# A change to a kernel

A Trainium2 kernel in raw Bass. Each change is traced through the code before it is run; then its result is given, and at the end why.

## The inputs

From the reference program:

~~~python
D_MODEL = 1024
BATCH = 1
SEQ = 512
DEPTH = 2
HEAD_DIM = 64
ROT_DIM = HEAD_DIM // 4
ROPE_THETA = 500000.0
NORM_EPS = 1e-6
Q_BLOCK = 128
D_FF = 2816
SB_HEADS = 4
NSA_HEADS = 8
NSA_GROUPS = 2
NSA_HPG = NSA_HEADS // NSA_GROUPS
NSA_CMP_LEN = 32
NSA_CMP_STRIDE = 16
NSA_CMP_HIDDEN = 2 * HEAD_DIM
NSA_SEL_LEN = 64
NSA_SEL_N = 16
NSA_WINDOW = 512
NSA_FORCED_SCORE = 1.0e4
DSA_HEADS = 4
DSA_IDX_HEADS = 8
DSA_IDX_DIM = 32
DSA_IDX_ROT = DSA_IDX_DIM // 4
DSA_TOPK = 256
SB_W = SB_HEADS * HEAD_DIM
NSA_QW = NSA_HEADS * HEAD_DIM
NSA_KVW = NSA_GROUPS * HEAD_DIM
DSA_QW = DSA_HEADS * HEAD_DIM
IN_WIDTHS = (SB_W, SB_W, SB_W,
             NSA_QW, NSA_KVW, NSA_KVW, NSA_KVW, NSA_KVW, NSA_KVW, NSA_KVW, 3 * NSA_HEADS,
             DSA_QW, HEAD_DIM, HEAD_DIM, DSA_IDX_HEADS * DSA_IDX_DIM, DSA_IDX_DIM, DSA_IDX_HEADS)
D_IN = sum(IN_WIDTHS)
DEPTH_2 = 1
HEADS_PER_GROUP = 8
DILATED_GROUPS = ((128, 1), (512, 4), (2048, 16))
N_GROUPS = len(DILATED_GROUPS)
def setup_inputs(seed=0):
    out = dict(first_inputs(seed))
    for name, value in second_inputs(seed + 1).items():
        if name != "x":
            out[name + "_2"] = value
    return out
def setup_inputs(seed=0):
    import zlib
    import numpy as np
    out = dict(_drawn_inputs(seed))
    spreads = {}
    factors = {'ffn1_norm': 2.922,
     'nsa_q_norm': 8.0,
     'nsa_k_norm': 8.0,
     'dsa_q_norm': 8.0,
     'dsa_k_norm': 8.0,
     'ffn2_norm': 4.012,
     'b_glu_2': 24.033,
     'b_conv_ln_2': 24.805,
     'rel_bias_table_2': 8.0,
     'g_pre_mix_2': 8.0,
     'b_dw_2': 31.689,
     'g_conv_ln_2': 8.0,
     'b_conv_out_2': 37.349,
     'g_post_mix_2': 8.0,
     'g_pre_ffn_2': 7.27,
     'g_post_ffn_2': 8.0}
    for name, (base, spread) in spreads.items():
        noise = np.random.default_rng([zlib.crc32(name.encode()), seed]).standard_normal(out[name].shape)
        drawn = base * np.exp(spread * noise) if base else spread * noise
        out[name] = jnp.asarray(drawn.astype(out[name].dtype))
    for name, factor in factors.items():
        out[name] = (out[name] * factor).astype(out[name].dtype)
    return out
~~~

## The kernel

This version passes the check below. Parts that the changes do not touch are left out, as marked.

~~~python
import math
from contextlib import ExitStack
import numpy as np
import concourse.bass as bass
from concourse import mybir
P = 128
F32 = mybir.dt.float32
F32R = mybir.dt.float32r
ALU = mybir.AluOpType
ACT = mybir.ActivationFunctionType
AX = mybir.AxisListType
D, S, L = 1024, 512, 2
KD = D // P
TB = S // P
DFF = 2816
FT = DFF // P
EPS = 1e-6
LN_EPS = 1e-5
NEG = -1e30
# ... lines 20 to 25 stand in the diff
IDX_D = 32
GATE = 2 * HD
SMALL = GATE + 24 + 8
QS = HD ** -0.5
NG, NH2, CW = 3, 8, 31
CU = S + CW - 1
# ... lines 32 to 36 left out
class Place:
    def __init__(self, nc, start):
        self.nc, self.at, self.most = nc, start, start
    def tensor(self, name, cols, dtype=F32):
        t = self.nc.alloc_sbuf_tensor_at(name, [P, cols], dtype, offset=self.at)
        self.at += -(-cols * 4 // 32) * 32
        assert self.at <= 229368, (name, self.at)
        return t
# ... lines 45 to 58 stand in the diff
    eps_col = fixed.tensor("eps_col", 2)
    val = [fixed.tensor(f"val{i}", S) for i in range(2)]
    sq = [fixed.tensor(f"sq{i}", S) for i in range(2)]
# ... lines 62 to 72 left out
    mix = Place(nc, arena)
    o_t = mix.tensor("o_t", KD * S)
    rs_full = mix.tensor("rstd_full", S)
    part3 = Place(nc, mix.at)
    o_hi = part3.tensor("o_hi", KD * S, F32R)
# ... lines 78 to 83 stand in the diff
    v_nat = mix.tensor("v_nat", TB * 512)
    small = mix.tensor("small", TB * SMALL)
    sb_t = mix.tensor("sb_t", 4 * S)
# ... lines 87 to 93 left out
    zn = [part1.tensor(f"zn{i}", 512) for i in range(TB)]
# ... lines 95 to 97 left out
    hid = [part1.tensor(f"hid{i}", NC if i < 2 else P) for i in range(4)]
    part2 = Place(nc, mix.at)
    sb_z = part2.tensor("sb_z", 1280)
    sb_a = part2.tensor("sb_a", 1280)
# ... lines 102 to 121 stand in the diff
        return gn[:, 1280 + kv * HD:1280 + (kv + 1) * HD]
    def pe_t(q):
        return gn[:, 1408 + q * STRIDE:1408 + (q + 1) * STRIDE]
    def const(n, cols=[0]):
# ... lines 126 to 141 left out
    merge = Place(nc, blk.at)
# ... lines 143 to 157 left out
    bias_t = [blk.tensor(f"bias_t{i}", 1280) for i in range(2)]
    neg_m3 = blk.tensor("neg_m3", 8)
# ... lines 160 to 165 stand in the diff
        return b2[:, B2[name][0] + i:B2[name][0] + i + 1]
    def tile(t, k, n=S):
        return t[:, k * n:(k + 1) * n]
    bank = [nc.alloc_psum_tensor(f"bank{i}", [P, S], F32) for i in range(8)]
# ... lines 170 to 173 left out
    raw_full = [sem(f"raw_full{s}") for s in range(SLOTS)]
    unit_hi, unit_lo, unit_used = sem("unit_hi_done"), sem("unit_lo_done"), sem("unit_used")
# ... lines 176 to 178 left out
    bias_made, bias_stored = sem("bias_made"), sem("bias_stored")
    bias_in = [sem(f"bias_in{i}") for i in range(2)]
# ... lines 181 to 188 stand in the diff
    nums = [v.num for v in s.values()]
    assert nums == list(range(nums[0], nums[0] + len(nums)))
    phase_sems = range(nums[0], nums[-1] + 1)
    def fence(e, f):
        e.drain().then_inc(arrived, 1)
        if e is nc.gpsimd:
            e.wait_ge(arrived, 4 * f + 4)
            e.sem_inc(passed, 1)
# ... lines 197 to 200 left out
    def split_hi(act, r, u):
        act.wait_ge(raw_full[u % SLOTS], 16 * (r + u // SLOTS + 1))
        if not isinstance(r, int) or r * SLOTS + u >= SLOTS:
            act.wait_ge(unit_used, SLOTS * r + u - (SLOTS - 1) + 1)
        nc.scalar.activation(w_hi[u % SLOTS][:], raw[u % SLOTS][:], ACT.Copy).then_inc(unit_hi, 1)
    def split_lo(dve, r, u):
        dve.wait_ge(unit_hi, SLOTS * r + u + 1)
        nc.vector.tensor_tensor(w_lo[u % SLOTS][:], raw[u % SLOTS][:], w_hi[u % SLOTS][:].bitcast(F32),
                                ALU.subtract).then_inc(unit_lo, 1)
    def three(out_ap, w_h, w_l, r_h, r_l, first, last):
        nc.tensor.matmul(out_ap, w_h, r_h, start=first, stop=False)
        nc.tensor.matmul(out_ap, w_h, r_l, start=False, stop=False)
        return nc.tensor.matmul(out_ap, w_l, r_h, start=False, stop=last)
    def unit_product(pe, r, u, dst, hi, lo, k0=0, n=8, first=True, last=True, late=None, each=None):
        pe.wait_ge(unit_lo, SLOTS * r + u + 1)
        for k in range(n):
            w = slice(k * P, (k + 1) * P)
            if late is not None and k == n - 1:
                pe.wait_ge(late, n)
            if each is not None:
                pe.wait_ge(each, k + 1)
            mm = three(dst, w_hi[u % SLOTS][:, w], w_lo[u % SLOTS][:, w], tile(hi, k0 + k), tile(lo, k0 + k),
                       first and k == 0, last and k == n - 1)
        mm.then_inc(unit_used, 1)
# ... lines 225 to 260 left out
        nc.scalar.activation(hk, xk, ACT.Copy, scale=gain).then_inc(s["h_hi"], 1)
# ... lines 262 to 293 left out
        rd = r + FT // 2
# ... lines 295 to 314 left out
        rd = r + FT // 2
# ... lines 316 to 330 left out
    def ffn_dve(dve, f, r, g=None, last=False):
# ... lines 332 to 334 left out
        nc.vector.tensor_copy(rs_ffn[:], bank[6][:]).then_inc(s["rs_out"], 1)
# ... lines 336 to 345 left out
                        nc.vector.tensor_tensor(silu[t][:], bank[t][:], rs_ffn[:], ALU.mult).then_inc(s["gate"], 1)
# ... lines 347 to 349 left out
                nc.vector.tensor_tensor(val[t][:], silu[t][:], bank[2 + t][:], ALU.mult).then_inc(s["up"], 1)
# ... lines 351 to 356 left out
        rd = r + FT // 2
        def down(i, final=False):
            for t in range(4):
# ... lines 360 to 366 left out
                else:
                    ins = nc.vector.scalar_tensor_tensor(out=x[:, a], in0=bank[4 + t % 2][:], scalar=0.5, in1=x[:, a],
# ... lines 369 to 389 left out
    def natural_unit(pe, r, u, banks, k0, nk, cols, first, last):
# ... lines 391 to 397 left out
        mm.then_inc(unit_used, 1)
    def transposes(pe, c, b):
        pe.wait_ge(s["roped"], 4 * c + b + 1)
        for j in range(4):
            mm = nc.tensor.transpose(bank[chunk_banks(c)[b]][:, j * P:(j + 1) * P], zn[b][:, j * P:(j + 1) * P], ident)
# ... lines 403 to 408 stand in the diff
        sum_pe(pe)
        for u in range(1, 6):
            unit_product(pe, r, u, bank[u][:], h_hi, h_lo)
# ... lines 412 to 435 left out
        for u in range(24, 32):
            kv, part = (u - 24) // 4, (u - 24) % 4
            pe.wait_ge(unit_lo, SLOTS * r + u + 1)
            pe.sem_inc(passed, 1)
            for i in range(8):
                pos, q = 8 * (part % 2) + i, 2 * kv + part // 2
                w = slice(i * P, (i + 1) * P)
                for xs, ws in ((xc_hi, w_hi), (xc_lo, w_hi), (xc_hi, w_lo)):
                    for g in range(G):
                        half = slice(64 * g, 64 * g + 64)
                        blocks = xs[q][half, :].rearrange("p (c l) -> p c l", l=STRIDE)[:, part // 2:part // 2 + NC, pos]
                        mm = nc.tensor.matmul(bank[[6, 7, 0, 1][2 * kv + g]][0:NC, 0:P], blocks, ws[u % SLOTS][half, w],
                                              start=(part == 0 and i == 0 and xs is xc_hi and ws is w_hi),
                                              stop=(part == 3 and i == 7 and ws is w_lo))
            mm.then_inc(unit_used, 1)
            for cb in TURN_AFTER.get(u, ()):
# ... lines 452 to 457 stand in the diff
                for g in range(G):
                    mm = nc.tensor.transpose(bank[5 - kv][:, g * NC:(g + 1) * NC], zn[2 * kv + g][0:NC, 0:P], ident[0:NC, 0:NC])
                mm.then_inc(s["hid_tr"], 1)
            if u == 29:
                pe.wait_ge(s["hid"], 2)
# ... lines 463 to 478 stand in the diff
        for u in range(32):
            def out_t(c, b):
                act.wait_ge(s["turned"], 4 * c + b + 1)
                src = bank[chunk_banks(c)[b]][:, 0:512].rearrange("p (j t) -> p j t", j=4)
                dst = heads_t[:, 4 * c * S:4 * (c + 1) * S].rearrange("p (j t) -> p j t", j=4)[:, :, b * P:(b + 1) * P]
                for lo, hi, scale in {0: ((0, 4, QS),), 1: ((0, 2, 1.0), (2, 4, QS)), 2: ((0, 4, 1.0),)}[c]:
                    a = nc.scalar.activation(dst[:, lo:hi, :], src[:, lo:hi, :], ACT.Copy, scale=scale)
                a.then_inc(s["t_out"], 1)
            for c in range(3):
# ... lines 488 to 494 stand in the diff
                act.wait_ge(s["x_val"], q + 1)
                act.wait_ge(s["pad"], 1)
                nc.scalar.activation(xc_hi[q][:, 0:S], val[q % 2][:], ACT.Copy).then_inc(s["x_hi"], 1)
            if u == 9:
                act.wait_ge(s["stat_rs"], 1)
                act.wait_ge(unit_used, SLOTS * r + u + 1 + 1)
# ... lines 501 to 530 left out
            if u in (28, 31):
                kv = 0 if u == 28 else 1
# ... lines 533 to 536 left out
            if u in (29, 31):
                kv = 0 if u == 29 else 1
                act.wait_ge(s["hid_tr"], kv + 1)
                for g in range(G):
                    n = 1 if kv == 0 else 4
                    nc.scalar.activation(hid[2 * kv + g][:, 0:n * NC].rearrange("p (n c) -> p n c", n=n),
                                         bank[5 - kv][:, g * NC:(g + 1) * NC].unsqueeze(1).to_broadcast([P, n, NC]), ACT.Copy).then_inc(s["hid"], 1)
        act.wait_ge(s["vcb_zero"], 1)
        act.wait_ge(s["cmp_mm"], 1)
        for h in range(4):
            rows = slice(32 * h, 32 * h + 32)
# ... lines 548 to 553 stand in the diff
        def link(ins):
            steps[0] += 1
            ins.then_inc(s["dve_step"], 1)
            dve.wait_ge(s["dve_step"], steps[0])
        stats_dve(dve, 0)
        nc.vector.tensor_copy(rs_full[:], bank[6][:]).then_inc(s["rs_out"], 1)
        dve.wait_ge(s["rs_out"], 1)
# ... lines 561 to 580 left out
        def normalise(q, z, rows, n, gain, cos, sin):
            b = q % 4 if q < 12 else 0
            p = rows.stop
            dve.wait_ge(s["head_std"], q + 1)
            link(nc.vector.reciprocal(hrs[rows, 0:n], hstd[rows, b * 8:b * 8 + n]))
            zv = z[rows, 0:n * HD].rearrange("p (h d) -> p h d", d=HD)
            link(nc.vector.tensor_tensor(zv, zv, hrs[rows, 0:n].unsqueeze(2).to_broadcast([p, n, HD]), ALU.mult))
            link(nc.vector.tensor_tensor(z[rows, 0:n * HD], z[rows, 0:n * HD], gain, ALU.mult))
# ... lines 589 to 595 stand in the diff
                if q == 0:
                    dve.wait_ge(s["mixer_in"], 32)
                    for t in xc_hi + xc_lo:
                        z = nc.vector.memset(t[:, S:S + STRIDE].bitcast(F32), 0.0)
                    z.then_inc(s["pad"], 1)
                if q >= 2:
                    dve.wait_ge(s["x_lo"], q - 1)
# ... lines 603 to 636 left out
    JOBS, BATCHES = 20, 5
# ... lines 638 to 646 left out
        bt = j // 4
# ... lines 648 to 655 left out
    def place(b, bt, c=0):
        return JOBS * b + 4 * bt + c
    LAG = 2
    def tile_of(q):
        n, kb = divmod(q - 5, 4)
        return (n, kb) if 0 <= n < BATCHES * TB and kb <= n // BATCHES else None
    def tile_no(n, kb):
        b, bt = divmod(n, BATCHES)
# ... lines 664 to 671 left out
        return next((g for g in GROUPS if q == 4 * last_batch(*g) + 5), None)
# ... lines 673 to 675 left out
        return next((g for g in GROUPS if q == 4 * last_batch(*g) + 5 + g[0] + LAG + 1), None)
# ... lines 677 to 679 left out
        b, at = divmod(q, JOBS)
# ... lines 681 to 693 left out
        return bank[2 + ring_no[use] % 3]
# ... lines 695 to 702 stand in the diff
                pe.wait_ge(s["ring_out"], ring_no[use] - 2)
            return ring_bank(use)
        def scores(a):
            b, bt, c, half, query, key, need = job(a)
            if b == 0:
                pe.wait_ge(s["split_lo"], need)
            if a >= 2:
# ... lines 710 to 718 stand in the diff
            for c in range(4):
                mm = nc.tensor.transpose(dst[:, c * P:(c + 1) * P], prob[n % 2][:, c * S + kb * P:c * S + (kb + 1) * P], ident)
            mm.then_inc(s["ring_in"], 1)
        def values(n, kb):
# ... lines 723 to 730 stand in the diff
                rows = slice(64 * h, 64 * h + 64)
                if bt < 4:
                    v0 = kb * 512 + SB_H * HD + (bt // 2) * P + h * HD
                    v, cols, probs = v_nat[:, v0:v0 + HD], slice((bt % 2) * 256, (bt % 2) * 256 + 256), p_t[:, h * 256:h * 256 + 256]
                else:
                    v, cols = small[:, kb * SMALL:kb * SMALL + HD], slice(0, 256)
                    probs = p_t[:].rearrange("p (i h t) -> p h i t", i=2, h=2)[:, h]
                mm = nc.tensor.matmul(dst[rows, cols], v, probs, start=(kb == 0 and bt in (0, 2, 4)), stop=(kb == b), skip_group_check=True)
            mm.then_inc(s["job_pv"], 1)
        def spread_weights(b, k):
            pe.wait_ge(s["coef"], group_no(b, k) + 1)
            dst = ring(("spread", b, k))
# ... lines 743 to 752 left out
        def compressed(b):
            if b == 0:
                pe.wait_ge(s["split_lo"], 10)
            dst = [ring(("compressed", b, g)) for g in range(G)]
            for h in range(4):
                query = slice(h * S + b * P, h * S + (b + 1) * P)
                for p, (q, k) in enumerate(((qk_hi, kc_hi), (qk_hi, kc_lo), (qk_lo, kc_hi))):
                    for g in range(G):
                        half = slice(64 * g, 64 * g + 64)
# ... lines 762 to 777 left out
        def stick(h, slot):
            half = slice(64 * (h % 2), 64 * (h % 2) + 64)
# ... lines 780 to 790 left out
            if slot in SUM_MADE:
# ... lines 792 to 801 left out
                mm.then_inc(s["sb_c"], 1)
            if slot == PV_SLOT:
                pe.wait_ge(s["sb_w"], h + 1)
                for j in range(TB):
                    n = S - j * P
# ... lines 807 to 820 stand in the diff
                compressed(b)
# ... lines 822 to 827 left out
            if b < TB:
# ... lines 829 to 835 stand in the diff
                act.wait_ge(s["sb_zm"], 3 * (h + 1))
                nc.scalar.activation(sb_a[:], sb_z[:], ACT.Abs).then_inc(s["sb_abs"], 1)
                act.wait_ge(s["sb_abs"], h + 1)
                nc.scalar.activation(sb_a[:], sb_a[:], ACT.Exp, scale=-1.0).then_inc(s["sb_e"], 1)
            elif slot == LN_SLOT:
                act.wait_ge(s["sb_e"], h + 1)
                nc.scalar.activation(sb_a[:], sb_a[:], ACT.Ln, bias=one_col).then_inc(s["sb_ln"], 1)
            elif slot == W_SLOT:
                act.wait_ge(s["sb_d"], 3 * (h + 1))
                nc.scalar.activation(sb_z[:], sb_z[:], ACT.Exp).then_inc(s["sb_w"], 1)
            elif slot == OUT_SLOT:
                act.wait_ge(s["sb_o"], h + 1)
                rows = slice(64 * (h % 2), 64 * (h % 2) + 64)
                nc.scalar.activation(o_t[rows, (h // 2) * S:(h // 2 + 1) * S], bank[6][rows, :], ACT.Copy).then_inc(s["sb_out"], 1)
        def arrives(use):
# ... lines 851 to 860 stand in the diff
                act.wait_ge(s["job_red"], q)
                if (q - 1) % 4 == 0 and n >= 2:
                    act.wait_ge(s["ring_in"], ring_no["turn", n - 2, (n - 2) // BATCHES] + 1)
                nc.scalar.activation(prob[n % 2][:, c * S:c * S + w], neg_s[(q - 1) % 2][:, 0:w], ACT.Exp, scale=-1.0,
                                     bias=neg_m[:, m:m + 1], accum_out=den[:, m:m + 1]).then_inc(s["job_exp"], 1)
# ... lines 866 to 891 left out
            if spread(q):
                g, w = group_no(*spread(q)), 512 if spread(q)[1] < 2 else 256
                src = arrives(("spread", *spread(q)))
                if g >= 2:
                    act.wait_ge(s["o_out"], g - 1)
                nc.scalar.activation(spread_c[g % 2][:, 0:w], src[:, 0:w], ACT.Copy).then_inc(s["ring_out"], 1)
            if b < TB and at == CMP_EXP:
                act.wait_ge(s["cmp_sub"], b + 1)
# ... lines 900 to 905 stand in the diff
        for b in range(TB):
            for k in range(2):
                g = 2 * b + k
                pool.wait_ge(s["ring_out"], ring_no["compressed out", b, 0] + 1)
                pool.wait_ge(s["o_part"], g + 1)
                if k == 1:
# ... lines 912 to 918 stand in the diff
            steps[0] += 1
            ins.then_inc(s["dve_step"], 1)
            dve.wait_ge(s["dve_step"], steps[0])
        sm = small[:].rearrange("p (b c) -> p b c", b=TB)
        def stick(h, slot):
            if slot in Z_READ:
# ... lines 925 to 928 left out
                for j in STICK_BLOCKS[i]:
# ... lines 930 to 932 left out
                    ins = nc.vector.tensor_tensor(sb_z[:, at:at + P], bank[6][:, src:src + P], mask_strict, ALU.add)
# ... lines 934 to 942 left out
                nc.vector.tensor_tensor(sb_z[:, at:at + n], sb_z[:, at:at + n], bank[6][:, 0:n], ALU.subtract).then_inc(s["sb_d"], 1)
# ... lines 944 to 967 left out
            nc.vector.tensor_tensor(cp, cp, cmp_m[:, 8:16].unsqueeze(2).to_broadcast([P, 8, NC]), ALU.mult).then_inc(s["cmp_scaled"], 1)
        def weigh(b, k):
# ... lines 970 to 972 left out
            if k < 2:
                link(ins)
                for e in range(2):
                    c4 = coef[:, m + 4 * e:m + 4 * e + 4].rearrange("p (g h) -> p g h", g=G)
                    gates = gate_of(b)[:, 1 + k, :].rearrange("p (g h) -> p g h", g=G)[:, :, 2 * e:2 * e + 2]
                    ins = nc.vector.tensor_tensor(c4, c4, gates, ALU.mult)
# ... lines 979 to 981 left out
            dve.wait_ge(s["job_pv"], tile_no(last_batch(b, k), b) + 1)
# ... lines 983 to 987 left out
                nc.vector.tensor_tensor(part_o[:], o_bank_of(b, k)[:], spread_c[g % 2][:], ALU.mult).then_inc(s["o_part"], 1)
                dve.wait_ge(s["o_part"], p + 1)
                dve.sem_inc(s["o_out"], 1)
# ... lines 991 to 993 left out
        def reduce(a):
# ... lines 995 to 1000 left out
            nc.vector.tensor_tensor_reduce(out=neg_s[a % 2][:, 0:n], in0=bank[a % 2][:, 0:n], in1=mask, scale=-1.0, scalar=3e38,
                                           op0=ALU.add, op1=ALU.min, accum_out=neg_m[:, m:m + 1]).then_inc(s["job_red"], 1)
            if b > 0 and j < 16:
                src = index_s if j == 0 else picked
                if j == 0:
                    dve.wait_ge(s["idx_acc"], 8 * b)
                link(nc.vector.max(top8[:, 0:8], src[:, 0:n]))
# ... lines 1008 to 1022 stand in the diff
                weigh(*weighted(q))
# ... lines 1024 to 1026 left out
                compressed_shift(b)
            if b < TB and at == CMP_SCALE:
# ... lines 1029 to 1069 stand in the diff
                act.wait_ge(s["x_new"], 4 * i + t + 3)
                act.wait_ge(s["ssq_add"], 4 * i + t + 1)
                a = bass.ds(4 * i * S + t * S, S)
                nc.scalar.activation(sq[t % 2][:], x[:, a], ACT.Square).then_inc(s["sq"], 1)
                scaled_hi(act, x[:, a], h_hi[:, a], gains[:, bass.ds(gn_col + 4 * i + t, 1)])
# ... lines 1075 to 1110 stand in the diff
                dve.wait_ge(unit_used, SLOTS * (rd + i) + t + 1 + 1)
                a = bass.ds(4 * i * S + t * S, S)
                nc.vector.tensor_tensor(x[:, a], x[:, a], bank[6 + t % 2][:], ALU.add).then_inc(s["x_new"], 1)
                scaled_lo(dve, x[:, a], h_hi[:, a], h_lo[:, a], gains[:, bass.ds(gn_col + 4 * i + t, 1)], 4 * i + t + 1)
# ... lines 1115 to 1249 left out
                    nc.scalar.activation(tile(h_hi, k), val[k % 2][:], ACT.Copy).then_inc(s["h_hi"], 1)
# ... lines 1251 to 1301 left out
        nc.vector.tensor_copy(ssq[:], bank[6][:]).then_inc(s["rs_out"], 1)
# ... lines 1303 to 1311 left out
            nc.vector.tensor_tensor(tile(h_lo, k), val[k % 2][:], tile(h_hi, k).bitcast(F32), ALU.subtract).then_inc(s["h_lo"], 1)
        taps = [(c, k) for c in range(KD) for k in range(CW)]
        at = [0]
# ... lines 1315 to 1373 left out
                nc.vector.tensor_reduce(neg_m2[:, n:n + 1], neg_m3[:, 0:3], AX.X, ALU.min).then_inc(s["job_red"], 1)
# ... lines 1375 to 1444 left out
            nc.scalar.activation(tile(o_hi2, t), bank[t % 2][:], ACT.Copy).then_inc(s["o_hi"], 1)
# ... lines 1446 to 1496 left out
        dve.sem_inc(s["branches"], 1)
# ... lines 1498 to 1500 left out
            nc.vector.tensor_tensor(tile(o_lo2, t), bank[t % 2][:], tile(o_hi2, t).bitcast(F32), ALU.subtract).then_inc(s["o_lo"], 1)
# ... lines 1502 to 1533 left out
                nc.vector.tensor_tensor(m_lo2[:, a], val[t % 2][:], m_hi2[:, a].bitcast(F32), ALU.subtract).then_inc(s["m_lo"], 1)
# ... lines 1535 to 1573 left out
    with nc.Block() as block:
# ... lines 1575 to 1596 left out
        def _(pe):
            pe.sem_inc(unit_used, 1)
            bias_rows_pe(pe)
            with pe.Fori(0, L) as l:
# ... lines 1601 to 1608 stand in the diff
            ffn_pe(pe, F2 + 2, R2 + 22, post=True)
        @block.scalar
        def _(act):
# ... lines 1612 to 1622 left out
            for u in range(1, AHEAD):
                split_hi(act, 0, u)
            with act.Fori(0, L) as l:
# ... lines 1626 to 1633 stand in the diff
            ffn_act(act, F2 + 2, R2 + 22, last=True)
        @block.vector
        def _(dve):
# ... lines 1637 to 1651 left out
            dve.wait_ge(consts_loaded, 16)
            with dve.Fori(0, L) as l:
# ... lines 1654 to 1661 stand in the diff
            ffn_dve(dve, F2 + 2, R2 + 22, last=True)
# ... lines 1663 to 1679 left out
def whole_units(w):
    return column_tiles(w).reshape(-1, P, UNIT)
# ... lines 1682 to 1698 left out
def mixer_units(a, l):
    w, parts, at = a["w_in"][l], {}, 0
# ... lines 1701 to 1706 left out
    turned = np.concatenate([parts[n] for n in ("nkc", "nvc", "sb_q", "sb_k")], 1)
    values = np.concatenate([parts[n] for n in ("sb_v", "nvs", "nvw")], 1)
    heads = np.concatenate([nq] + [parts[n] for n in ("nks", "nkw", "dq", "dk", "dk", "iq", "ik", "ik", "ik", "ik")], 1)
    small = np.concatenate([parts[n] for n in ("dv", "dv", "gate", "iw")], 1)
# ... lines 1711 to 1719 stand in the diff
    aw = NG * NH2 * HD
# ... lines 1721 to 1726 left out
    merge = np.stack([whole_units(ga), whole_units(gc), whole_units(a["w_conv_out_2"][0])], 1).reshape(-1, P, UNIT)
# ... lines 1728 to 1741 left out
def mixer_constants():
# ... lines 1743 to 1747 left out
    tables = [by_block(x) for x in (*rope_table(t, 16), *rope_table(t, 8))]
# ... lines 1749 to 1796 left out
~~~

## The check

Each version is built for the chip and then run in the instruction-level simulator with its race detector on. The run must end, and the outputs must be finite and agree with the reference within bounds. A version can fail by a data race, a semaphore race, a deadlock, NaN or inf, wrong values, a read of memory that it has not written, or a refusal by the build. The simulator fills memory that was never written with NaN and refuses most reads of bytes that still belong to an earlier tile. The race detector takes semaphore waits and drains, with what follows from them, as order. Queue order serves between TensorE's matmuls and transposes, except in the row-tile case below; on another engine it does not order a compute instruction's write after an earlier compute instruction's read, whatever the distance. It also counts as data races, when nothing orders them, two engines on one PSUM bank and 32-partition quadrant, reads included; two matmuls from different row tiles of one tiling mode into one bank and quadrant; and two Pool instructions in which different Q7 cores both read or both write the same 16 partitions, the cores being counted from each operand's start partition. A wait on an engine's compute instruction covers its earlier compute instructions. Most reads of SBUF or PSUM bytes last written under another tensor's name are refused, padding included.

## Change 1, to the kernel above

~~~diff
--- before.py
+++ after.py
@@ -20,6 +20,7 @@
 UNIT = 8 * P
 SLOTS = 4
 AHEAD = 3
+GATE_UNITS, GATE_SLOTS = 16, 2
 FFN_UNITS = 2 * FT + KD * 3
 HD, G, SB_H = 64, 2, 4
 STRIDE, NC = 16, 32
@@ -45,14 +46,18 @@
 def program(nc, A, out, layers=L, dumps=()):
     n_units = A["units"].shape[0]
     fixed = Place(nc, 16512)
+    x_at = fixed.at
     x = fixed.tensor("x", KD * S)
     h_hi_at = fixed.at
     h_hi = fixed.tensor("h_hi", KD * S, F32R)
     h_lo = fixed.tensor("h_lo", KD * S, F32R)
     raw = [fixed.tensor(f"unit_raw{s}", UNIT) for s in range(SLOTS)]
-    w_hi_at = fixed.at
-    w_hi = [fixed.tensor(f"unit_hi{s}", UNIT, F32R) for s in range(SLOTS)]
-    w_lo = [fixed.tensor(f"unit_lo{s}", UNIT, F32R) for s in range(SLOTS)]
+    w_hi, w_lo = [], []
+    for i in range(SLOTS):
+        if i == GATE_SLOTS:
+            w_idle_at = fixed.at
+        w_hi.append(fixed.tensor(f"unit_hi{i}", UNIT, F32R))
+        w_lo.append(fixed.tensor(f"unit_lo{i}", UNIT, F32R))
     cst = fixed.tensor("constants", A["constants"].shape[1])
     gains = fixed.tensor("gains", A["gains"].shape[1])
     tiny = fixed.tensor("norm_small", 8)
@@ -78,6 +83,7 @@
     o_lo = part3.tensor("o_lo", KD * S, F32R)
     m_hi = part3.tensor("m_hi", KD * S, F32R)
     m_lo = part3.tensor("m_lo", KD * S, F32R)
+    mc_at = mix.at
     mc = mix.tensor("mixer_constants", A["mixer_constants"].shape[1])
     heads_at = mix.at
     heads_t = mix.tensor("heads_t", 12 * S)
@@ -102,20 +108,25 @@
     relu, neg_s, index_s = val, sq, ssq
     prob = [part2.tensor(f"prob{i}", 4 * S) for i in range(2)]
     prob_t = [part2.tensor(f"prob_t{i}", S) for i in range(3)]
-    idle = Place(nc, w_hi_at)
-    qk_hi = idle.tensor("qk_hi", 9 * S, F32R)
+    idle = Place(nc, w_idle_at)
+    qk_hi = nc.alloc_sbuf_tensor_at("qk_hi", [P, KD * S], F32R, offset=x_at)
+    dk_hi = idle.tensor("dk_hi", S, F32R)
     qk_lo = nc.alloc_sbuf_tensor_at("qk_lo", [P, 9 * S], F32R, offset=heads_at)
     kc_lo = nc.alloc_sbuf_tensor_at("kc_lo", [P, NC], F32R, offset=kc_at)
-    kc_hi = idle.tensor("kc_hi", NC, F32R)
     picked, mask_k = idle.tensor("picked", S), idle.tensor("mask_k", S)
     spread_c = [idle.tensor(f"spread_c{i}", S) for i in range(2)]
     part_o = idle.tensor("part_o", S)
-    cmp_t, neg_m, den, coef = idle.tensor("cmp_t", 256), idle.tensor("neg_m", 80), idle.tensor("den", 80), idle.tensor("coef", 80)
+    cmp_t, gate_z = idle.tensor("cmp_t", 256), idle.tensor("gate_z", S)
+    tables = Place(nc, mc_at + 4 * (3 * P + S))
+    neg_m, den, coef = tables.tensor("neg_m", 80), idle.tensor("den", 80), idle.tensor("coef", 80)
+    kc_hi = tables.tensor("kc_hi", NC, F32R)
+    assert tables.at <= heads_at
     cmp_m, top8 = idle.tensor("cmp_m", 16), idle.tensor("top8", 8)
-    assert idle.at <= w_hi_at + 8 * UNIT * 4
+    assert idle.at <= w_idle_at + 2 * (SLOTS - GATE_SLOTS) * UNIT * 4
     cmp_s = part2.tensor("cmp_s", 256)
     cmp_p = cmp_s
-    sig = [part3.tensor(f"sig{i}", S) for i in range(3)]
+    sig_ab = [part3.tensor(f"sig_ab{i}", 2 * S) for i in range(2)]
+    sig_c = [part3.tensor(f"sig_c{i}", S) for i in range(2)]
     part = [silu_tile for silu_tile in (part3.tensor(f"part{i}", S) for i in range(3))]
     norm_heads = (8, 8, 2)
     def w2(kv):
@@ -160,6 +171,8 @@
     neg_m2, den2, rden2 = (blk.tensor(n, 32) for n in ("neg_m2", "den2", "rden2"))
     o_bank_cols = slice(256, 256 + HD)
     y_mix = nc.alloc_sbuf_tensor_at("y_mix", [P, KD * S], F32, offset=c_hi_at)
+    x_kept = nc.dram_tensor("x_kept", (P, KD * S), F32, kind="Internal").ap()
+    gates_kept = nc.dram_tensor("gates_kept", (GATE_UNITS, P, S), F32, kind="Internal").ap()
     bias_once = nc.dram_tensor("bias_once", (NG * NH2, BW), F32, kind="Internal").ap()
     bias_dram = nc.dram_tensor("bias_rows", (NG * NH2, P * BW), F32, kind="Internal").ap()
     def bc(name, i):
@@ -181,8 +194,8 @@
     s = {}
     for n in ("gains_in bias_tab_in bias_mm bias_out_a bias_out_v glu qk_out o_out conv job_parts mean centred c_norm c_val c_hi c_lo ya_out x_post y_norm "
               "sq_summed stat_sum stat_std stat_rs stat_diag rstd h_f32 h_hi h_lo "
-              "dve_step x_val x_hi x_lo pad sb_out v_out t_out turned roped small_out hid cmp_mm cmp_keys cmp_turned mixer_in zn head_sum head_std gates vcb_zero "
-              "job_red job_sc job_exp job_tr job_pv pt_out ring_in ring_out o_part gate up gate_free rs_out hid_n hid_tr split_hi split_lo coef cmp_scaled sb_z sb_sp sb_c sb_w sb_o sb_d sb_zm sb_abs sb_e sb_ln idx_acc "
+              "dve_step x_val x_hi x_lo pad sb_out v_out t_out turned roped small_out hid cmp_mm cmp_keys cmp_turned mixer_in zn head_sum head_std gates vcb_zero x_sent x_back gate_z gate_sent sig_in "
+              "job_red job_sc job_exp job_tr job_pv pt_out ring_in ring_out o_part gate up sig_ab rs_out hid_n hid_tr split_hi split_lo coef cmp_scaled sb_z sb_sp sb_c sb_w sb_o sb_d sb_zm sb_abs sb_e sb_ln idx_acc "
               "cmp_exp cmp_sub merged_o o_hi o_lo o_tr sig branches part_sum m_val m_hi m_lo "
               "silu prod act_hi act_lo x_new sq zeroed ssq_add").split():
         s[n] = sem(n)
@@ -403,6 +416,18 @@
         mm.then_inc(s["turned"], 1)
     TURN_AFTER = {15: [(0, 0), (0, 1)], 16: [(0, 2)], 17: [(0, 3)], 19: [(1, 0), (1, 1)], 20: [(1, 2)], 21: [(1, 3)],
                   23: [(2, 0), (2, 1)], 24: [(2, 2)], 25: [(2, 3)]}
+    def gate_products(pe, r, e, first, end):
+        if first == 0:
+            pe.wait_ge(unit_lo, SLOTS * r + e + 1)
+        if first == 0 and e > 0:
+            pe.wait_ge(s["gate_z"], e)
+        w_h, w_l = w_hi[e % GATE_SLOTS], w_lo[e % GATE_SLOTS]
+        for i in range(first, end):
+            k = slice(i // 3 * P, (i // 3 + 1) * P)
+            w, h = ((w_h, h_hi), (w_h, h_lo), (w_l, h_hi))[i % 3]
+            mm = nc.tensor.matmul(bank[7][:], w[:, k], tile(h, i // 3), start=(i == 0), stop=(i == 23), skip_group_check=True)
+        if end == 24:
+            mm.then_inc(unit_used, 1)
     def mix1_pe(pe, f, r):
         unit_product(pe, r, 0, bank[0][:], h_hi, h_lo, each=s["h_lo"])
         fence(pe, f)
@@ -452,6 +477,8 @@
                 transposes(pe, *cb)
             if u in (28, 31):
                 kv = 0 if u == 28 else 1
+                if kv == 1:
+                    gate_products(pe, r + 8, 0, 0, 12)
                 pe.wait_ge(s["hid_n"], 2 * kv + 2)
                 if kv == 0:
                     pe.wait_ge(s["t_out"], 3 * TB)
@@ -463,16 +490,19 @@
                 for g in range(G):
                     mm = nc.tensor.matmul(bank[2][0:NC, g * HD:(g + 1) * HD], hid[g][:, 0:NC], w2(0), start=True, stop=True)
                 mm.then_inc(s["cmp_keys"], 1)
+        gate_products(pe, r + 8, 0, 12, 18)
         pe.wait_ge(s["hid"], 4)
         for g in range(G):
             mm = nc.tensor.matmul(bank[3][:, g * HD:(g + 1) * HD], hid[2 + g][:, 0:P], w2(1), start=True, stop=True)
         mm.then_inc(s["cmp_mm"], 1)
+        gate_products(pe, r + 8, 0, 18, 24)
         pe.wait_ge(s["roped"], 13)
         nc.tensor.transpose(bank[5][:, 0:NC], kcn[0:NC, 0:P], ident[0:NC, 0:NC]).then_inc(s["cmp_turned"], 1)
     def mix1_act(act, f, r, l):
         fence(act, f)
         act.dma_start(mc[:], A["mixer_constants"]).then_inc(s["mixer_in"], 16)
         act.dma_start(gn[:], A["mixer_gains"][l]).then_inc(s["mixer_in"], 16)
+        act.dma_start(x_kept, x[:]).then_inc(s["x_sent"], 16)
         stats_act(act, 0, eps_col[:, 0:1])
         ends = {13: 0, 17: 1, 21: 2}
         act.wait_ge(s["mixer_in"], 32)
@@ -488,7 +518,7 @@
                 for b, at in enumerate((16, 16, 17, 18)):
                     if u == at + 4 * c:
                         out_t(c, b)
-            if u + AHEAD < 32:
+            if u + AHEAD < 32 + GATE_SLOTS:
                 split_hi(act, r, u + AHEAD)
             if u in (1, 2, 3, 4):
                 q = u - 1
@@ -548,6 +578,7 @@
             nc.scalar.activation(vc_blk[rows, h * P:(h + 1) * P], bank[3][rows, 0:P], ACT.Copy)
         act.wait_ge(s["cmp_turned"], 1)
         nc.scalar.activation(kc_t[:], bank[5][:, 0:NC], ACT.Copy)
+        act.wait_ge(s["x_sent"], 16)
     def mix1_dve(dve, f, r):
         fence(dve, f)
         steps = [0]
@@ -589,7 +620,7 @@
             return rope(z[rows, 0:n * HD], rows, n, HD, 8, cos, sin)
         every = slice(0, P)
         for u in range(32):
-            if u + AHEAD < 32:
+            if u + AHEAD < 32 + GATE_SLOTS:
                 split_lo(dve, r, u + AHEAD)
             if u in (1, 2, 3, 4):
                 q = u - 1
@@ -695,8 +726,43 @@
     def group_no(b, k):
         return 3 * b + k
     def o_bank_of(b, k):
-        return bank[(5, 7)[group_no(b, k) % 2]]
-    def mix2_pe(pe, f):
+        return bank[5]
+    GATE_PLAN = [(1, 0, 2)] + [(e, 2 + 3 * (e - 2), 3) for e in range(2, 8)] + [(e, 20 + 4 * (e - 8), 4) for e in range(8, 13)]
+    GATE_PLAN += [(13, 40, 7), (14, 47, 7), (15, 54, 6), (16, 62, 16)]
+    GATE_FROM = {1: 12}
+    GATE_TO = {16: 16}
+    gate_end = {0: -1, **{e: q + n - 1 for e, q, n in GATE_PLAN}}
+    def gate_piece(q):
+        for e, q0, n in GATE_PLAN:
+            if q0 <= q < q0 + n:
+                a, z = GATE_FROM.get(e, 0), GATE_TO.get(e, 24)
+                return e, a + (z - a) * (q - q0) // n, a + (z - a) * (q - q0 + 1) // n
+        return None
+    def gate_split_at(q, late):
+        return next((e for e in range(2, GATE_UNITS + 2) if q == gate_end[e - 2] + 1 + late), None)
+    def gate_ended(q):
+        return next((e for e in range(1, GATE_UNITS) if gate_end[e] == q), None)
+    def gate_hi(act, r, e):
+        act.wait_ge(raw_full[e % SLOTS], 16 * (r + e // SLOTS + 1))
+        act.wait_ge(unit_used, SLOTS * r + e)
+        nc.scalar.activation(w_hi[e % GATE_SLOTS][:], raw[e % SLOTS][:], ACT.Copy).then_inc(unit_hi, 1)
+    def gate_lo(dve, r, e):
+        dve.wait_ge(unit_hi, SLOTS * r + e + 1)
+        nc.vector.tensor_tensor(w_lo[e % GATE_SLOTS][:], raw[e % SLOTS][:], w_hi[e % GATE_SLOTS][:].bitcast(F32),
+                                ALU.subtract).then_inc(unit_lo, 1)
+    def gate_out(dve, r, e):
+        dve.wait_ge(unit_used, SLOTS * r + e + 2)
+        if e > 0:
+            dve.wait_ge(s["gate_sent"], 16 * e)
+        nc.vector.tensor_tensor(gate_z[:], bank[7][:], rs_full[:], ALU.mult).then_inc(s["gate_z"], 1)
+    def gate_send(act, e):
+        act.wait_ge(s["gate_z"], e + 1)
+        act.dma_start(gates_kept[e], gate_z[:]).then_inc(s["gate_sent"], 16)
+    def qk_hi_at(half, cols):
+        return qk_hi[half, cols] if cols.start < KD * S else dk_hi[half, cols.start - KD * S:cols.stop - KD * S]
+    def qk_hi_tile(t):
+        return tile(qk_hi, t) if t < KD else dk_hi[:]
+    def mix2_pe(pe, f, r):
         fence(pe, f)
         def ring(use):
             if ring_no[use] >= 3:
@@ -710,9 +776,9 @@
                 pe.wait_ge(s["job_red"], a - 1)
             keys = slice(key, key + (b + 1) * P)
             dst = bank[a % 2][:, 0:(b + 1) * P]
-            nc.tensor.matmul(dst, qk_hi[half, query], qk_hi[half, keys], start=True, stop=False)
+            nc.tensor.matmul(dst, qk_hi[half, query], qk_hi_at(half, keys), start=True, stop=False)
             nc.tensor.matmul(dst, qk_hi[half, query], qk_lo[half, keys], start=False, stop=False)
-            nc.tensor.matmul(dst, qk_lo[half, query], qk_hi[half, keys], start=False, stop=True).then_inc(s["job_sc"], 1)
+            nc.tensor.matmul(dst, qk_lo[half, query], qk_hi_at(half, keys), start=False, stop=True).then_inc(s["job_sc"], 1)
         def turn(n, kb):
             pe.wait_ge(s["job_exp"], 4 * n + 4)
             dst = ring(("turn", n, kb))
@@ -723,8 +789,8 @@
             b, bt = divmod(n, BATCHES)
             g = group_no(b, bt // 2)
             pe.wait_ge(s["ring_out"], ring_no["turn", n, kb] + 1)
-            if kb == 0 and bt in (0, 2, 4) and g >= 2:
-                pe.wait_ge(s["o_out"], g - 1)
+            if kb == 0 and bt in (0, 2, 4) and g >= 1:
+                pe.wait_ge(s["o_out"], g)
             p_t = prob_t[tile_no(n, kb) % 3]
             dst = o_bank_of(b, bt // 2)
             for h in range(2):
@@ -807,14 +873,22 @@
                     mm = nc.tensor.matmul(bank[6][:, j * P:S], v_nat[:, j * 512 + (h // 2) * P:j * 512 + (h // 2 + 1) * P],
                                           sb_z[:, SB_OFF[j]:SB_OFF[j] + n], start=(j == 0), stop=(j == 3))
                 mm.then_inc(s["sb_o"], 1)
+        def opens_group(q):
+            t = tile_of(q - LAG)
+            return t is not None and t[1] == 0 and t[0] % BATCHES in (0, 2, 4)
+        gate_products(pe, r, 1, 0, GATE_FROM[1])
         for q in range(SLOT_END + 1):
             b, at = divmod(q, JOBS)
             if q < SLOTS2:
                 scores(q)
-            if tile_of(q - LAG):
+            if gate_piece(q):
+                gate_products(pe, r, *gate_piece(q))
+            if tile_of(q - LAG) and not opens_group(q):
                 values(*tile_of(q - LAG))
             if tile_of(q):
                 turn(*tile_of(q))
+            if opens_group(q):
+                values(*tile_of(q - LAG))
             for bh in index_heads(q):
                 index(*bh)
             if b < TB and at == CMP_SCORES:
@@ -829,7 +903,7 @@
                 stick(b, at)
     def block_of(t, count, b):
         return o_t[:, t * S:(t + count) * S].rearrange("p (i t) -> p i t", i=count)[:, :, b * P:(b + 1) * P]
-    def mix2_act(act, f):
+    def mix2_act(act, f, r):
         fence(act, f)
         def stick(h, slot):
             if slot == EXP_SLOT:
@@ -851,10 +925,13 @@
             act.wait_ge(s["ring_in"], ring_no[use] + 1)
             return ring_bank(use)
         for i, t in enumerate(QK_ORDER):
-            nc.scalar.activation(tile(qk_hi, t), tile(heads_t, t), ACT.Copy).then_inc(s["split_hi"], 1)
+            nc.scalar.activation(qk_hi_tile(t), tile(heads_t, t), ACT.Copy).then_inc(s["split_hi"], 1)
         nc.scalar.activation(kc_hi[:], kc_t[:], ACT.Copy).then_inc(s["split_hi"], 1)
+        gate_send(act, 0)
         for q in range(SLOT_END + 1):
             b, at = divmod(q, JOBS)
+            if gate_ended(q - 2):
+                gate_send(act, gate_ended(q - 2))
             if 1 <= q <= SLOTS2:
                 eb, bt, c, *_ = job(q - 1)
                 m, n, w = place(eb, bt, c), (q - 1) // 4, (eb + 1) * P
@@ -900,6 +977,9 @@
                 nc.scalar.activation(cmp_p[:], cmp_s[:], ACT.Exp).then_inc(s["cmp_exp"], 1)
             if b < TB:
                 stick(b, at)
+            if gate_split_at(q, 0):
+                gate_hi(act, r, gate_split_at(q, 0))
+        act.wait_ge(s["gate_sent"], 16 * GATE_UNITS)
     def mix2_pool(pool, f, l):
         fence(pool, f)
         bias_copies_pool(pool, l)
@@ -912,7 +992,7 @@
                     pool.wait_ge(s["merged_o"], g)
                 nc.gpsimd.tensor_tensor(block_of(2, 4, b), block_of(2, 4, b), part_o[:].rearrange("p (i t) -> p i t", i=4),
                                         ALU.add).then_inc(s["merged_o"], 1)
-    def mix2_dve(dve, f):
+    def mix2_dve(dve, f, r):
         fence(dve, f)
         steps = [0]
         def link(ins):
@@ -1008,15 +1088,18 @@
                 link(nc.vector.match_replace(picked[:, 0:n], top8[:, 0:8], src[:, 0:n], -3e38))
                 if j == 15:
                     link(nc.vector.tensor_scalar(mask_k[:, 0:n], picked[:, 0:n], -2e38, NEG, ALU.is_gt, ALU.mult))
+        gate_out(dve, r, 0)
         for i, t in enumerate(QK_ORDER):
             dve.wait_ge(s["split_hi"], i + 1)
-            nc.vector.tensor_tensor(tile(qk_lo, t), tile(heads_t, t), tile(qk_hi, t).bitcast(F32), ALU.subtract).then_inc(s["split_lo"], 1)
+            nc.vector.tensor_tensor(tile(qk_lo, t), tile(heads_t, t), qk_hi_tile(t).bitcast(F32), ALU.subtract).then_inc(s["split_lo"], 1)
         dve.wait_ge(s["split_hi"], 10)
         nc.vector.tensor_tensor(kc_lo[:], kc_t[:], kc_hi[:].bitcast(F32), ALU.subtract).then_inc(s["split_lo"], 1)
         for q in range(SLOT_END + 1):
             b, at = divmod(q, JOBS)
             if q < SLOTS2:
                 reduce(q)
+            if gate_ended(q - 1):
+                gate_out(dve, r, gate_ended(q - 1))
             for bh in index_heads(q - 1):
                 index_sum(*bh)
             if weighted(q):
@@ -1029,41 +1112,70 @@
                 compressed_scale(b)
             if b < TB:
                 stick(b, at)
+            if gate_split_at(q, 1):
+                gate_lo(dve, r, gate_split_at(q, 1))
+    MERGE_UNITS = 2 * KD
+    def c_unit(m):
+        return 2 * m - 1 if m else 0
+    def br_unit(m):
+        return 2 * m + 2 if m < KD - 1 else MERGE_UNITS - 1
+    MERGE_ORDER = {c_unit(m): ("c", m) for m in range(KD)}
+    MERGE_ORDER.update({br_unit(m): ("branch", m) for m in range(KD)})
+    def c_bank(m):
+        return bank[(7, 0)[m % 2]]
     def mix3_pe(pe, f, r):
+        gate_products(pe, r - GATE_UNITS // SLOTS, GATE_UNITS, GATE_TO[GATE_UNITS], 24)
         fence(pe, f)
-        with pe.Fori(0, KD) as m:
-            for g in range(3):
-                pe.wait_ge(s["gate_free"], 3 * m + g + 1)
-                unit_product(pe, r + m, g, bank[g][:], h_hi, h_lo)
-            pe.wait_ge(s["branches"], m + 1)
-            pe.wait_ge(s["o_lo"], KD)
-            pe.wait_ge(unit_lo, SLOTS * (r + m) + 3 + 1)
+        for u in range(1, MERGE_UNITS):
+            kind, m = MERGE_ORDER[u]
+            if kind == "c":
+                if m >= 2:
+                    pe.wait_ge(s["gate"], m - 1)
+                unit_product(pe, r, u, c_bank(m)[:], h_hi, h_lo)
+                continue
+            if m > 0:
+                pe.wait_ge(s["branches"], m)
+            else:
+                pe.wait_ge(s["o_lo"], KD)
+            pe.wait_ge(unit_lo, SLOTS * r + u + 1)
             for k in range(KD):
                 br = 0 if k < 2 else 1 if k < 6 else 2
                 w = slice(k * P, (k + 1) * P)
-                mm = three(bank[3 + br][:], w_hi[3][:, w], w_lo[3][:, w], tile(o_hi, k), tile(o_lo, k), k in (0, 2, 6), k in (1, 5, 7))
+                mm = three(bank[3 + br][:], w_hi[u % SLOTS][:, w], w_lo[u % SLOTS][:, w], tile(o_hi, k), tile(o_lo, k),
+                           k in (0, 2, 6), k in (1, 5, 7))
             mm.then_inc(unit_used, 1)
         pe.wait_ge(s["m_lo"], KD - 1)
-        rd = r + KD
+        rd = r + MERGE_UNITS // SLOTS
         with pe.Fori(0, 2) as i:
             for t in range(4):
                 pe.wait_ge(s["x_new"], 4 * i + t + 1)
                 unit_product(pe, rd + i, t, bank[6 + t % 2][:], m_hi, m_lo, late=s["m_lo"])
     def mix3_act(act, f, r, gn_col):
+        def gates_in(m):
+            act.dma_start(sig_ab[m % 2][:].rearrange("p (e t) -> p e t", e=2),
+                          gates_kept[2 * m:2 * m + 2].rearrange("e p t -> p e t")).then_inc(s["sig_in"], 16)
         fence(act, f)
-        for u in range(AHEAD):
-            split_hi(act, r, u)
+        gates_in(0)
+        gates_in(1)
+        act.dma_start(x[:], x_kept).then_inc(s["x_back"], 16)
         for t in range(KD):
             nc.scalar.activation(tile(o_hi, t), tile(o_t, t), ACT.Copy).then_inc(s["o_hi"], 1)
-        with act.Fori(0, KD) as m:
-            for g in range(3):
-                split_hi(act, r + m, g + AHEAD)
-                act.wait_ge(s["gate"], 3 * m + g + 1)
-                nc.scalar.activation(sig[g][:], sig[g][:], ACT.Sigmoid).then_inc(s["sig"], 1)
-            split_hi(act, r + m, 3 + AHEAD)
+            if t == 3:
+                split_hi(act, r, GATE_SLOTS)
+        for u in range(MERGE_UNITS):
+            kind, m = MERGE_ORDER[u]
+            split_hi(act, r, u + AHEAD)
+            if kind == "c":
+                act.wait_ge(s["gate"], m + 1)
+                nc.scalar.activation(sig_c[m % 2][:], sig_c[m % 2][:], ACT.Sigmoid).then_inc(s["sig"], 1)
+                continue
+            act.wait_ge(s["sig_in"], 16 * (m + 1))
+            nc.scalar.activation(sig_ab[m % 2][:], sig_ab[m % 2][:], ACT.Sigmoid).then_inc(s["sig_ab"], 1)
             act.wait_ge(s["m_val"], m + 1)
-            nc.scalar.activation(m_hi[:, bass.ds(m * S, S)], val[0][:], ACT.Copy).then_inc(s["m_hi"], 1)
-        rd = r + KD
+            nc.scalar.activation(tile(m_hi, m), val[0][:], ACT.Copy).then_inc(s["m_hi"], 1)
+            if m + 2 < KD:
+                gates_in(m + 2)
+        rd = r + MERGE_UNITS // SLOTS
         with act.Fori(0, 2) as i:
             for t in range(4):
                 split_hi(act, rd + i, t + AHEAD)
@@ -1075,36 +1187,31 @@
     def mix3_dve(dve, f, r, gn_col):
         fence(dve, f)
         dve.sem_inc(s["x_new"], 2)
-        dve.sem_inc(s["gate_free"], 3)
-        dve.sem_inc(s["branches"], 1)
-        for u in range(AHEAD):
-            split_lo(dve, r, u)
         for t in range(KD):
             dve.wait_ge(s["o_hi"], t + 1)
             nc.vector.tensor_tensor(tile(o_lo, t), tile(o_t, t), tile(o_hi, t).bitcast(F32), ALU.subtract).then_inc(s["o_lo"], 1)
-        with dve.Fori(0, KD) as m:
-            for g in range(4):
-                split_lo(dve, r + m, g + AHEAD)
-                if g < 3:
-                    dve.wait_ge(unit_used, SLOTS * (r + m) + g + 1 + 1)
-                    dve.wait_ge(s["branches"], m + 1)
-                    ins = nc.vector.tensor_tensor(sig[g][:], bank[g][:], rs_full[:], ALU.mult)
-                    ins.then_inc(s["gate"], 1)
-                    dve.wait_ge(s["gate"], 3 * m + g + 1)
-                    dve.sem_inc(s["gate_free"], 1)
-            dve.wait_ge(unit_used, SLOTS * (r + m) + 4 + 1)
-            dve.wait_ge(s["sig"], 3 * m + 3)
-            nc.vector.tensor_tensor(part[0][:], sig[0][:], bank[3][:], ALU.mult)
-            nc.vector.tensor_tensor(part[1][:], sig[1][:], bank[4][:], ALU.mult)
-            nc.vector.tensor_tensor(part[2][:], sig[2][:], bank[5][:], ALU.mult).then_inc(s["branches"], 1)
-            dve.wait_ge(s["branches"], m + 2)
+            if t == 4:
+                split_lo(dve, r, GATE_SLOTS)
+        for u in range(MERGE_UNITS):
+            kind, m = MERGE_ORDER[u]
+            split_lo(dve, r, u + AHEAD)
+            dve.wait_ge(unit_used, SLOTS * r + u + 1 + 1)
+            if kind == "c":
+                nc.vector.tensor_tensor(sig_c[m % 2][:], c_bank(m)[:], rs_full[:], ALU.mult).then_inc(s["gate"], 1)
+                continue
+            dve.wait_ge(s["sig"], m + 1)
+            dve.wait_ge(s["sig_ab"], m + 1)
+            nc.vector.tensor_tensor(part[0][:], sig_ab[m % 2][:, 0:S], bank[3][:], ALU.mult)
+            nc.vector.tensor_tensor(part[1][:], sig_ab[m % 2][:, S:2 * S], bank[4][:], ALU.mult)
+            nc.vector.tensor_tensor(part[2][:], sig_c[m % 2][:], bank[5][:], ALU.mult).then_inc(s["branches"], 1)
+            dve.wait_ge(s["branches"], m + 1)
             nc.vector.tensor_tensor(part[0][:], part[0][:], part[1][:], ALU.add).then_inc(s["part_sum"], 1)
             dve.wait_ge(s["part_sum"], m + 1)
             nc.vector.tensor_tensor(val[0][:], part[0][:], part[2][:], ALU.add).then_inc(s["m_val"], 1)
             dve.wait_ge(s["m_hi"], m + 1)
-            a = bass.ds(m * S, S)
-            nc.vector.tensor_tensor(m_lo[:, a], val[0][:], m_hi[:, a].bitcast(F32), ALU.subtract).then_inc(s["m_lo"], 1)
-        rd = r + KD
+            nc.vector.tensor_tensor(tile(m_lo, m), val[0][:], tile(m_hi, m).bitcast(F32), ALU.subtract).then_inc(s["m_lo"], 1)
+        rd = r + MERGE_UNITS // SLOTS
+        dve.wait_ge(s["x_back"], 16)
         with dve.Fori(0, 2) as i:
             for t in range(4):
                 split_lo(dve, rd + i, t + AHEAD)
@@ -1601,8 +1708,8 @@
                 r, f = l * PER_LAYER, l * PHASES
                 ffn_pe(pe, f, r)
                 mix1_pe(pe, f + 1, r + 17)
-                mix2_pe(pe, f + 2)
-                mix3_pe(pe, f + 3, r + 25)
+                mix2_pe(pe, f + 2, r + 25)
+                mix3_pe(pe, f + 3, r + 29)
                 ffn_pe(pe, f + 4, r + 35)
             blk1_pe(pe, F2, R2)
             blk2_pe(pe, F2 + 1, R2 + 13)
@@ -1626,8 +1733,8 @@
                 r, f = l * PER_LAYER, l * PHASES
                 ffn_act(act, f, r, 3 * KD * l + KD)
                 mix1_act(act, f + 1, r + 17, l)
-                mix2_act(act, f + 2)
-                mix3_act(act, f + 3, r + 25, 3 * KD * l + 2 * KD)
+                mix2_act(act, f + 2, r + 25)
+                mix3_act(act, f + 3, r + 29, 3 * KD * l + 2 * KD)
                 ffn_act(act, f + 4, r + 35, 3 * KD * l + 3 * KD)
             blk1_act(act, F2, R2)
             blk2_act(act, F2 + 1, R2 + 13)
@@ -1654,8 +1761,8 @@
                 r, f = l * PER_LAYER, l * PHASES
                 ffn_dve(dve, f, r, 3 * KD * l + KD)
                 mix1_dve(dve, f + 1, r + 17)
-                mix2_dve(dve, f + 2)
-                mix3_dve(dve, f + 3, r + 25, 3 * KD * l + 2 * KD)
+                mix2_dve(dve, f + 2, r + 25)
+                mix3_dve(dve, f + 3, r + 29, 3 * KD * l + 2 * KD)
                 ffn_dve(dve, f + 4, r + 35, 3 * KD * l + 3 * KD)
             blk1_dve(dve, F2, R2)
             blk2_dve(dve, F2 + 1, R2 + 13)
@@ -1711,9 +1818,12 @@
     w1 = a["nsa_cmp_w1"][l].reshape(2, 4, 8, HD, P).transpose(0, 1, 3, 2, 4).reshape(8, HD, UNIT)
     gates = whole_units(a["w_gate"][l]).reshape(3, KD, P, UNIT)
     heads_b = a["w_br_b"][l].reshape(2, 4, HD, D).transpose(1, 0, 2, 3).reshape(512, D)
-    branches = whole_units(np.concatenate([a["w_br_a"][l], heads_b, a["w_br_c"][l]], 0))[None]
+    branches = whole_units(np.concatenate([a["w_br_a"][l], heads_b, a["w_br_c"][l]], 0))
+    merge = [gates[2, :1]]
+    for m in range(KD):
+        merge += [gates[2, m + 1:m + 2], branches[m:m + 1]]
     return [whole_units(turned), natural_units(values), natural_units(heads), small_units(small),
-            np.concatenate([w1, w1], 1), np.concatenate([gates, branches]).transpose(1, 0, 2, 3).reshape(4 * KD, P, UNIT),
+            np.concatenate([w1, w1], 1), gates[:2].transpose(1, 0, 2, 3).reshape(2 * KD, P, UNIT), np.concatenate(merge),
             whole_units(a["w_out"][l])]
 def block2_units(a):
     w = a["w_in_2"][0]
~~~

### Trace

1. The diff in order.
- Constants `GATE_UNITS, GATE_SLOTS = 16, 2`. `w_hi`/`w_lo` are interleaved, with `w_idle_at` at slot 2.
- `qk_hi` moves onto `x`. `dk_hi`, `gate_z` go to `idle`; `neg_m`, `kc_hi` go into `mc`. `sig` becomes `sig_ab` (2 × 2S) and `sig_c` (2 × S).
- DRAM `x_kept`, `gates_kept`; semaphores `x_sent x_back gate_z gate_sent sig_in sig_ab`, with `gate_free` gone.
- mix1: gate unit 0 into bank 7, two more splits, `x` sent to DRAM.
- mix2: `o_bank_of` is bank 5 only; gate units 1 to 16 go through bank 7.
- mix3: new unit order, gates read back, `x` restored.
- Calls pass `r + 25`, `r + 29`; unit packing is reordered.

2. Space in `idle`, in bytes: `dk_hi` 2048, `picked` and `mask_k` 4096 (6144), `spread_c` 4096 (10240), `part_o` 2048 (12288), `cmp_t` 1024 (13312), `gate_z` 2048 (15360), `den` and `coef` 640 (16000), `cmp_m` 64, `top8` 32: 16096. The limit is 2·2·1024·4 = 16384, so the assert holds. `tables` starts 3584 into `mc` and takes 448; the width of `mc` and the columns still live there are in left-out lines.

3. Space in `part3`: four 16384 tiles, `sig_ab` 8192, `sig_c` 4096, `part` 6144: 83968, or 6144 more than before. Visible below it: 16512 + 16384 + 32768 + 16384 + 32768 = 114816, `val`/`sq` 8192, `o_t`/`rs_full` 18432: 141440. Together 225408 against 229368. The constants, gains and lines 62 to 72 must fit in 3960; their sizes are left out, so this stays undecided.

4. Units: are they loaded in the consumed order? The old run was 32 units from r+25. Now 16 gates occupy r+25 to r+29 and 16 merge units r+29 to r+33, then `w_out` as before. `gates[:2].transpose(1, 0, 2, 3)` gives (m0,g0),(m0,g1), matching `gates_kept[2m:2m+2]`. Merge packing is g0, g1, b0, g2, b1, ..., g7, b6, b7. `c_unit` gives 0,1,3,...,13 and `br_unit` gives 2,4,...,14,15, which agrees; `gates[2, 8:9]` is empty.

5. Slots: `unit_used` begins at 1, so unit j done reads j+2. `gate_hi` waits for `SLOTS * r + e`, meaning unit e-2 done, which is right for two slots. Units 32 and 33 of mix1 land in slots 0 and 1. Units 16 and 17 go to `e % 2` = 0, 1, equal to merge slots 0, 1. mix3 then splits unit 2 at `GATE_SLOTS`, 3 at u=0, and 18 at u=15; the `w_out` loop begins with `t + AHEAD` = 3. No unit is skipped.

6. Bank 7 in mix1: it holds a compression sum until unit 27. Unit 31's gate product follows u==28's `hid_n` ≥ 2 and `t_out` ≥ 12 waits on PE. Reuse then waits on `gate_z` ≥ e. For e=16 `gate_z` must reach 16, which `gate_out(15)` gives. Its last 8 matmuls precede PE's mix3 fence, so bank 7 is complete before mix3's reader.

7. Can the gate schedule lock? At q=2 PE issues `scores(2)`, then gate unit 2 waits for `gate_z` ≥ 2. DVE reaches `gate_out(1)` at q=2 after `reduce(2)`, whose scores are already issued; `gate_sent` ≥ 16 comes from `gate_send(0)`, before ACT's loop. Middle: unit 9 ends at q=27, out at 28, sent at 29; unit 10 ends at 31. Last: unit 15 ends at 59, out at 60, sent at 61; PE needs `gate_z` 16 at q=62. For bank 5, an opening `values` is issued after `turn` and waits for `o_out` ≥ g; at b=3 the DVE `merge_out` falls in the same q, after that q's `reduce`, and its last `values` was issued earlier. No cycle shows.

8. `x`: ACT sends `x_kept` in mix1 and waits `x_sent` 16 before the next fence, so overwriting as `qk_hi` is ordered. `qk_hi` is written by ACT under its own name before PE reads it. In mix3 the DMA rewrites `x` under the name `x`, and DVE waits `x_back` 16 before its first add; ACT follows through `x_new`. This closes.

9. `gate_sent`: can two sends be in flight? `gate_send(e+1)` needs `gate_z` e+2, and `gate_out(e+1)` waits `gate_sent` 16(e+1). Each send has fully landed before the next begins, so this single semaphore is sound.

10. `sig_in`: the same question. `gates_in(0)` and `gates_in(1)` are issued back to back, both `.then_inc(s["sig_in"], 16)`, with no wait between. ACT's first use, at u=2, is `act.wait_ge(s["sig_in"], 16 * (m + 1))`, so 16 for m=0. Does anything between prove DMA 0 landed? ACT passes `o_hi` copies, splits and `gate` waits; these track weight units and DVE, not these DMAs. Does the shared ACT queue order them? The Trainium skill's DMA page says completion is not FIFO per issuing engine, and that two in-flight DMAs sharing one semaphore can meet the first threshold with the second's partial increments.

11. By numbers: the two DMAs may have given 8 + 8 increments, so the value is 16 while part of `sig_ab[0]` is unwritten, and the Sigmoid reads it. It recurs: after the m=0 work `gates_in(2)` goes out, while for m=1 the wait 32 may have been satisfied with `gates_in(1)` unfinished and `gates_in(2)` contributing. Only the last wait, 128 for m=7, covers every increment. In contrast `raw_full` and `bias_in` have one semaphore per slot, and `mixer_in` is waited for at the total 32.

12. Other mix3 buffers: `gates_in(m+2)` follows `m_val` m+1, after DVE read `sig_ab[m % 2]`. `c_bank(m)` reuse at m ≥ 2 waits `gate` m-1, the right count. Branch banks 3 to 5 wait `branches` m. `sig_c[m % 2]` for m+2 follows the parts of m in DVE order plus the `branches` wait. These close.

13. Weighing: the `sig_in` waits can be met by different DMAs' increments on every build of this program, a structural semaphore race. The SBUF total in step 3 is an open lesser risk for the build. The forecast is that the race detector reports a semaphore race on `sig_in` in mix3.

Verdict before the run: it fails with a semaphore race (chance of passing: 14 in 100).

### Result

The version failed with a semaphore race.

~~~text
SemaphoreRace: Activation (I-9824) waits for semaphore $176 sig_in >= 16, which can be met by Activation (I-9784) (incremented it to 16) and also by Activation (I-9785) (incremented it to 32): on hardware the wait may pass after either.
~~~

## Trying a fix

Steps 10 and 11 found this fault. The message's wait for `sig_in >= 16` on Activation is the one for m=0; I-9784 and I-9785 are likely `gates_in(0)` and `gates_in(1)`. One count per `sig_ab` buffer would repair this, and it keeps both loads in flight.

~~~diff
--- before.py
+++ after.py
@@ -195,5 +195,5 @@
     for n in ("gains_in bias_tab_in bias_mm bias_out_a bias_out_v glu qk_out o_out conv job_parts mean centred c_norm c_val c_hi c_lo ya_out x_post y_norm "
               "sq_summed stat_sum stat_std stat_rs stat_diag rstd h_f32 h_hi h_lo "
-              "dve_step x_val x_hi x_lo pad sb_out v_out t_out turned roped small_out hid cmp_mm cmp_keys cmp_turned mixer_in zn head_sum head_std gates vcb_zero x_sent x_back gate_z gate_sent sig_in "
+              "dve_step x_val x_hi x_lo pad sb_out v_out t_out turned roped small_out hid cmp_mm cmp_keys cmp_turned mixer_in zn head_sum head_std gates vcb_zero x_sent x_back gate_z gate_sent sig_in0 sig_in1 "
               "job_red job_sc job_exp job_tr job_pv pt_out ring_in ring_out o_part gate up sig_ab rs_out hid_n hid_tr split_hi split_lo coef cmp_scaled sb_z sb_sp sb_c sb_w sb_o sb_d sb_zm sb_abs sb_e sb_ln idx_acc "
               "cmp_exp cmp_sub merged_o o_hi o_lo o_tr sig branches part_sum m_val m_hi m_lo "
@@ -1154,5 +1154,5 @@
         def gates_in(m):
             act.dma_start(sig_ab[m % 2][:].rearrange("p (e t) -> p e t", e=2),
-                          gates_kept[2 * m:2 * m + 2].rearrange("e p t -> p e t")).then_inc(s["sig_in"], 16)
+                          gates_kept[2 * m:2 * m + 2].rearrange("e p t -> p e t")).then_inc(s[f"sig_in{m % 2}"], 16)
         fence(act, f)
         gates_in(0)
@@ -1170,5 +1170,5 @@
                 nc.scalar.activation(sig_c[m % 2][:], sig_c[m % 2][:], ACT.Sigmoid).then_inc(s["sig"], 1)
                 continue
-            act.wait_ge(s["sig_in"], 16 * (m + 1))
+            act.wait_ge(s[f"sig_in{m % 2}"], 16 * (m // 2 + 1))
             nc.scalar.activation(sig_ab[m % 2][:], sig_ab[m % 2][:], ACT.Sigmoid).then_inc(s["sig_ab"], 1)
             act.wait_ge(s["m_val"], m + 1)
~~~

Each of `sig_in0` and `sig_in1` now counts one buffer's loads, and `gates_in(m + 2)` is issued after the wait for load m on the same semaphore, so 16, 32, 48 and 64 each have one source. One semaphore more is needed; the message's number 176 leaves room below 256. `gate_sent`, `x_sent`, `x_back` and `mixer_in` show no such overlap. A second fault in the rest of mix3, or values not yet compared, remains the main risk. Chance of passing: 83 in 100.

The patched version passed the check.

The pass confirms the per-buffer semaphores under the check; nothing was run on a chip. The patch cures the race and keeps two loads in flight, so nothing of the change is given up. The forecast says `mixer_in` shows "no such overlap", but its two loads do overlap; the wait for their total of 32 makes that safe. The 50 names created after number 176 reach 226, now 227, so these still stay below 256.

## Why change 1 failed

Where the increments come from DMAs, as here, one that a wait does not count is safe only when it is ordered after the wait or after the increments that the wait counts. The second load was ordered after neither; the Trainium skill's DMA page asks for one semaphore per in-flight slot. Before the change, mix3 took its gates from PSUM behind `unit_used` and `gate` waits. On a chip the Sigmoid could read stale `sig_ab` bytes and give wrong values.

The trace in hindsight. The forecast was right, and steps 10 and 11 decided it. The total of 128 for m=7 recounts as eight loads of 16. One figure is slightly off: step 3 leaves the printed `norm_small` and `eps_col`, 32 bytes each, out of its sum, so its 3960 should read 3896; the verdict does not rest on it.

The message names only the first wait. Step 11's recurrence at 32 follows from the code but was not reported. Step 3 left the SBUF total open because sizes are left out; reaching the simulator settles that the build accepted it. The patched version differs from the failing one only in these semaphores and passed the check. That settles, under the simulator, the points closed in steps 5 to 9 and 12. Step 2's remark on columns of `mc` still live rested on left-out lines.

To carry over. For each wait for a count, list the increments of that semaphore that it does not count, and check that each is ordered after the wait or after the increments that the wait counts. Where DMAs in flight together share a semaphore and this fails, give each its own semaphore, or wait for their total.
